# A change to a kernel

A Trainium2 kernel in raw Bass. Each change is traced through the code before it is run; then its result is given, and at the end why.

## The inputs

From the reference program:

~~~python
D_MODEL = 1024
BATCH = 1
SEQ = 512
DEPTH = 2
A_HEADS = 8
A_HEAD_DIM = 64
IDX_HEADS = 8
IDX_DIM = 64
TOPK_MAX = 256
B_HEADS = 8
Q_RANK = 256
KV_RANK = 128
NOPE_DIM = 64
ROPE_DIM = 32
V_DIM = 64
ROPE_THETA = 10000.0
NUM_BUCKETS = 32
MAX_DISTANCE = 128
D_FF = 2816
CONV_WIDTH = 3
Q_BLOCK = 128
LN_EPS = 1e-5
RMS_EPS = 1e-6
DEEPNORM_ALPHA = (2 * DEPTH) ** 0.25
DEEPNORM_BETA = (8 * DEPTH) ** -0.25
A_WIDTH = A_HEADS * A_HEAD_DIM
B_WIDTH = B_HEADS * V_DIM
SPLIT_SIZES = (A_WIDTH, A_WIDTH, A_WIDTH, IDX_HEADS * IDX_DIM, IDX_DIM, IDX_HEADS,
               Q_RANK, KV_RANK, ROPE_DIM, D_MODEL, D_MODEL)
IN_WIDTH = sum(SPLIT_SIZES)
CHUNK = 64
N_A_LAYERS = DEPTH // 2
N_B_LAYERS = DEPTH - N_A_LAYERS
RET_HEADS = 8
RET_QK_DIM = D_MODEL // RET_HEADS
RET_V_DIM = 2 * RET_QK_DIM
RET_QK_WIDTH = RET_HEADS * RET_QK_DIM
RET_WIDTH = RET_HEADS * RET_V_DIM
RET_IN_WIDTH = 2 * RET_QK_WIDTH + 2 * RET_WIDTH
DIFF_HEADS = 8
DIFF_V_DIM = 2 * DIFF_HEAD_DIM
EPS = 1e-6
def setup_inputs(seed=0):
    out = dict(first_inputs(seed))
    for name, value in second_inputs(seed + 1).items():
        if name != "x":
            out[name + "_2"] = value
    return out
def setup_inputs(seed=0):
    import zlib
    import numpy as np
    out = dict(_drawn_inputs(seed))
    spreads = {}
    factors = {'rel_bias': 8.0,
     'b_ada': 4.835,
     'q_norm_g': 8.0,
     'kv_norm_g': 8.0,
     'conv_b': 8.0,
     'kv_norm_2': 3.154,
     'lam_q2_2': 25.488,
     'lam_k2_2': 200.0,
     'sub_norm_b_2': 119.314,
     'lam_k1_2': 4.104}
    for name, (base, spread) in spreads.items():
        noise = np.random.default_rng([zlib.crc32(name.encode()), seed]).standard_normal(out[name].shape)
        drawn = base * np.exp(spread * noise) if base else spread * noise
        out[name] = jnp.asarray(drawn.astype(out[name].dtype))
    for name, factor in factors.items():
        out[name] = (out[name] * factor).astype(out[name].dtype)
    return out
~~~

## The kernel

This version passes the check below. Parts that the changes do not touch are left out, as marked.

~~~python
import math
from contextlib import ExitStack
import numpy as np
import concourse.bass as bass
from concourse import mybir
fp32 = mybir.dt.float32
fp32r = mybir.dt.float32r
bf16 = mybir.dt.bfloat16
i32 = mybir.dt.int32
ALU = mybir.AluOpType
ACT = mybir.ActivationFunctionType
P = 128
D = 1024
S = 512
DEPTH = 2
KD = D // P
NB = S // P
H = 8
HD = 64
# ... lines 20 to 22 left out
TOPK = 128
# ... lines 24 to 28 left out
LN_EPS, RMS_EPS = 1e-5, 1e-6
# ... lines 30 to 39 stand in the diff
TILE2_Q, TILE2_V, TILE2_GATE, TILE2_OUTA, TILE2_K2, TILE2_V2, TILE2_Q2, TILE2_G2, TILE2_OUTB, TILES2 = (
# ... lines 41 to 71 left out
    for at, half in ((D_RC, 64), (D_DC, 32)):
# ... lines 73 to 76 left out
    for at, half in ((D_SW1, 64), (D_SW2, 32)):
# ... lines 78 to 85 left out
def build(nc, a):
    ctx = ExitStack()
    with ctx:
        base = -(-nc.sbuf_base // 64) * 64
        def sb(name, shape, at, dt=fp32):
            return nc.alloc_sbuf_tensor_at(name, shape, dt, offset=base + int(at))
        def sem(name):
            return ctx.enter_context(nc.semaphore(name))
# ... lines 94 to 97 left out
        h_hi = sb("h_hi", [P, KD, S], 64 * KB, fp32r)
        h_lo = sb("h_lo", [P, KD, S], 80 * KB, fp32r)
        at = 96 * KB
        fixed = {}
        def keep(name, cols, dt=fp32):
# ... lines 103 to 109 left out
        par = [keep(f"par{i}", NP1) for i in range(DEPTH)]
        assert at - par_at >= 4 * S
        par2 = keep("par2", NP2)
        mod = [keep(f"mod{i}", 48) for i in range(DEPTH)]
# ... lines 114 to 121 left out
        assert at <= 109 * KB, at
# ... lines 123 to 129 stand in the diff
        kr_raw = sb("kr_raw", [P, S], 157 * KB)
# ... lines 131 to 141 left out
        qm = sb("qm", [P, H, S], 141 * KB)
# ... lines 143 to 156 stand in the diff
        silu_one = sb("silu_one", [P, 1], 205 * KB)
# ... lines 158 to 163 left out
        ln_rstd = sb("ln_rstd", [P, S], 203 * KB)
# ... lines 165 to 170 stand in the diff
        step_d = sb("step_d", [P, 32, S], 141 * KB, bf16)
# ... lines 172 to 211 left out
        banks = [ctx.enter_context(nc.psum_tensor(f"bank{i}", [P, 512], fp32)) for i in range(8)]
# ... lines 213 to 218 left out
        tile_done = sem("tile_done")
        tile_evac = sem("tile_evac")
# ... lines 221 to 223 left out
        ada_used = sem("ada_used")
        ada_step = sem("ada_step")
        ada_sum = sem("ada_sum")
        ada_mod = sem("ada_mod")
# ... lines 228 to 257 left out
        logit = sem("logit")
        exp_done = sem("exp_done")
        t_done = sem("t_done")
        pt_evac = sem("pt_evac")
        pv_done = sem("pv_done")
        o_evac = sem("o_evac")
# ... lines 264 to 269 stand in the diff
        br_sum = sem("br_sum")
# ... lines 271 to 321 left out
        def tdone(l, t):
            return TILE_PRE + l * TILES + t + 1
# ... lines 324 to 328 left out
        NU = len(units)
        def aidx(l, kind):
            return 2 * l + 1 - kind
        def beside(counts, steps):
            plan = []
            for c in counts:
                plan.append(steps[:c])
                steps = steps[c:]
            return plan
# ... lines 338 to 348 stand in the diff
        block = ctx.enter_context(nc.Block())
        @block.sync
        def _(sp):
# ... lines 352 to 360 left out
            def ada(k, ring):
                sp.wait_ge(ada_used, k - 1)
                sp.dma_start(ring[k % 2][:, :], a["w_ada"][k]).then_inc(ada_full[k % 2], 16)
            def weights(l, m, src):
                n = slot_no(l, m)
                if n >= 2:
                    sp.wait_ge(w_ready, n - 1)
                sp.dma_start(w_raw[n % 2][:, 0:src.shape[-1]], src).then_inc(w_full[n % 2], 16)
# ... lines 369 to 387 left out
                    sp.dma_start(x[:, :, :], a["x"]).then_inc(x_loaded, 16)
# ... lines 389 to 398 stand in the diff
                                sp.wait_ge(tile_done, tdone(l, -1))
                        ada(k, ada_mid)
                        k += 1
                    if m == 5:
                        sp.wait_ge(kr_ready, l + 1)
# ... lines 404 to 413 stand in the diff
                    if u < 4:
# ... lines 415 to 417 left out
                        sp.wait_ge(s_done, aidx(l, 0) * NU)
                    else:
                        sp.wait_ge(logit, U - 3)
# ... lines 421 to 429 stand in the diff
                        for s in range(2):
                            weights(l, SLOT_DOWN + 2 * f + s, a["w_down"][l, 2 * f + s])
                    if l == 0 and f < 4:
                        if f == 0:
                            sp.wait_ge(tile_done, tdone(0, TILE_DOWN - 1))
# ... lines 435 to 460 left out
        def _(pool):
# ... lines 462 to 470 left out
            def lo_loop(first, count, cols):
                with pool.Fori(0, count // 2) as it:
                    for s in range(2):
                        pool.wait_ge(w_hi_done, it * 2 + (first + s + 1))
                        lo_parts((first + s) % 2, cols)
# ... lines 476 to 490 left out
            for l in range(DEPTH):
# ... lines 492 to 495 left out
                pool.wait_ge(w_ready, n + SLOT_UKV + 1)
                for h in range(H):
                    pool.wait_ge(q_rope, H * l + h + 1)
# ... lines 499 to 505 stand in the diff
                lo_loop(n + SLOT_UP + 2, SLOT_DOWN - SLOT_UP - 2, SLOT)
                lo_loop(n + SLOT_DOWN, SLOTS - SLOT_DOWN, GSLOT)
# ... lines 508 to 525 left out
        def _(pe):
            def wait_slot(l, m):
                pe.wait_ge(w_ready, slot_no(l, m) + 1)
            def wait_bank(l, t, nbanks=4):
                pe.wait_ge(tile_evac, tdone(l, t - nbanks))
            def mm3(out, w, cols, xh, xl, first, last):
                nc.tensor.matmul(out, w[0][:, cols], xh, start=first, stop=False)
                nc.tensor.matmul(out, w[0][:, cols], xl, start=False, stop=False)
                return nc.tensor.matmul(out, w[1][:, cols], xh, start=False, stop=last)
            def split(l, m):
                r = slot_no(l, m) % 2
                return w_hi[r], w_lo[r]
            def tile(out, w, at, xh, xl, ks, k0=0, first=True, last=True):
                for k in range(ks):
                    ins = mm3(out, w, slice(at + k * P, at + (k + 1) * P), xh[:, k0 + k, :], xl[:, k0 + k, :],
                              first and k == 0, last and k == ks - 1)
                return ins
            def tiles_loop(l, m, t, slots, after_slot=None):
                n = slot_no(l, m)
                with pe.Fori(0, slots // 2) as it:
                    for s in range(2):
                        pe.wait_ge(w_ready, it * 2 + (n + s + 1))
                        for q in range(2):
                            tt = t + 2 * s + q
                            pe.wait_ge(tile_evac, it * 4 + tdone(l, tt - 4))
                            tile(banks[tt % 4][:, :], split(l, m + s), q * D, h_hi, h_lo, KD).then_inc(tile_done, 1)
                        if after_slot:
# ... lines 553 to 560 stand in the diff
# ... lines 561 to 584 left out
            ada_group(0, 4, 0, 6)
            bias_units(NB - 1, 1)
# ... lines 587 to 595 stand in the diff
                for t in range(NU + 6):
# ... lines 597 to 610 left out
                    if 2 <= t <= NU + 1:
# ... lines 612 to 615 left out
                        if U >= 2:
# ... lines 617 to 623 stand in the diff
# ... lines 624 to 635 left out
                    if kind == 0 and t >= 5 and (t - 5) % H == H - 1:
# ... lines 637 to 660 stand in the diff
            def norm_stats(l, which, f):
                k = 2 * l + which
# ... lines 663 to 691 left out
            for l in range(DEPTH):
                first_slot(l, SLOT_IDX, TILE_IDX, h_hi, h_lo, h_ready, KD * hidx(l, 0))
                for m in range(1, 4):
                    slot_tiles(l, SLOT_IDX + m, TILE_IDX + 2 * m)
                    if m == 2:
                        pe.wait_ge(kr_ready, l + 1)
                        for b in range(NB):
# ... lines 699 to 705 stand in the diff
                    pe.wait_ge(c_sqd, 3 * l + j + 1)
                    pe.wait_ge(tile_evac, tdone(l, TILE_IDX + 7))
# ... lines 708 to 711 left out
                for u, (i, p) in enumerate(PAIRS):
                    n = (i + 1) * P
# ... lines 714 to 720 stand in the diff
# ... lines 721 to 736 left out
                w = split(l, SLOT_UQ)
                wait_slot(l, SLOT_UQ)
# ... lines 739 to 749 stand in the diff
                    wait_bank(l, TILE_UK + j)
                    tile(banks[j][:, :], w, j * P, c_hi, c_lo, 1, 2).then_inc(tile_done, 1)
                for m in range(NB):
                    wait_bank(l, TILE_UV + m)
# ... lines 754 to 756 left out
# ... lines 757 to 782 stand in the diff
                                      slice(0, P), w[0][:, k * 512:(k + 1) * 512], w[1][:, k * 512:(k + 1) * 512],
                                      kk == 0, kk == KD - 1)
                        if half:
                            ins.then_inc(tile_done, 1)
# ... lines 787 to 798 stand in the diff
                norm_stats(l, 0, 1)
                for f in range(2, KD):
                    if f % 2 == 0:
                        wait_slot(l, SLOT_OUT + f // 2)
# ... lines 803 to 1009 left out
        def _(act):
# ... lines 1011 to 1016 left out
            def chain(ins):
                nonlocal n_act
                n_act += 1
                ins.then_inc(act_c, 1)
                act.wait_ge(act_c, n_act)
            def split_hi(l, m, cols=SLOT):
                n = slot_no(l, m)
                act.wait_ge(w_full[n % 2], 16 * (n // 2 + 1))
                A_(w_hi[n % 2][:, 0:cols], w_raw[n % 2][:, 0:cols], ACT.Copy).then_inc(w_hi_done, 1)
# ... lines 1026 to 1070 left out
            def evac(l, t, out, nb=4, **how):
                act.wait_ge(tile_done, tdone(l, t))
# ... lines 1073 to 1079 stand in the diff
                if kind == 1:
# ... lines 1081 to 1089 stand in the diff
                        act.wait_ge(logit, U + 1)
                        A_(L[t % 3][:, 0:n], L[t % 3][:, 0:n], ACT.Exp, bias=nmax[:, t:t + 1], scale=-1.0,
                           accum_out=esum[:, t:t + 1]).then_inc(exp_done, 1)
                    if 2 <= t <= NU + 1:
# ... lines 1094 to 1096 left out
                        act.wait_ge(t_done, U + 1)
# ... lines 1098 to 1108 stand in the diff
                k = 2 * l + which
# ... lines 1110 to 1154 left out
            for l in range(DEPTH):
# ... lines 1156 to 1199 left out
                for h in range(H):
                    act.wait_ge(tile_done, tdone(l, TILE_UQ + h))
# ... lines 1202 to 1208 stand in the diff
                    A_(km[0:64, 2 * j, :], banks[j][0:64, :], ACT.Copy)
                    A_(km[0:64, 2 * j + 1, :], banks[j][64:128, :], ACT.Copy).then_inc(tile_evac, 1)
# ... lines 1211 to 1234 stand in the diff
                        split_hi(l, SLOT_BR + f // 4 + 3)
                    if f < KD:
                        act.wait_ge(br_sum, l * KD + f + 1)
                        A_(m_hi[:, f, :], banks[f % 4][:, :], ACT.Copy).then_inc(br_hi, 1)
# ... lines 1239 to 1403 left out
        def _(dve):
# ... lines 1405 to 1408 left out
            def chain(ins):
                nonlocal n_dve
                n_dve += 1
                ins.then_inc(dve_c, 1)
                dve.wait_ge(dve_c, n_dve)
            def f32(ap):
                return ap.bitcast(fp32)
# ... lines 1416 to 1443 left out
            def ada_halves(number, count, late, part, bank):
# ... lines 1445 to 1451 stand in the diff
                        else:
                            dve.wait_ge(ada_full[s], it * 16 + 16 * (number - 3))
# ... lines 1454 to 1466 left out
            def ada_step_at(number, part, s, k):
                acc, total, w = banks[3][:, :], ada_acc[0][:, part, :], ada_mid[s][:, k * 512:(k + 1) * 512]
                c = csilu[:, 4 * s + k:4 * s + k + 1]
                if k == 0:
                    dve.wait_ge(ada_full[s], 16 * (number - 3))
                if s == 0 and k == 0:
                    ins = V.tensor_scalar(acc, w, c, None, ALU.mult)
                else:
                    if k:
                        dve.wait_ge(ada_step, number * 6 + 3 * s + k)
                    else:
                        dve.wait_ge(ada_used, number * 2 + 1)
# ... lines 1479 to 1490 stand in the diff
            ada_halves(0, 1, 0, 0, 7)
# ... lines 1492 to 1512 left out
            def logits(l, kind, t):
# ... lines 1514 to 1527 left out
                V.tensor_tensor_reduce(out=out, in0=ps, in1=mask, scale=-1.0 if kind == 0 else -MLA_SCALE, scalar=3.0e38,
                                       op0=ALU.add, op1=ALU.min, accum_out=nmax[:, t:t + 1]).then_inc(logit, 1)
            def softmax(l, kind):
                Ai = aidx(l, kind)
# ... lines 1532 to 1543 stand in the diff
# ... lines 1544 to 1549 left out
                        if kind == 0 and h == 0 and i >= 2:
                            dve.wait_ge(yt_done, Ai * NB + i - 1)
# ... lines 1552 to 1569 stand in the diff
                with dve.Fori(0, steps) as it:
                    dve.wait_ge(dve_c, it * 2 + n_dve)
                    dve.nop(nofuse=True)
                    V.max(top8[:, :], sc).then_inc(dve_c, 1)
                    dve.wait_ge(dve_c, it * 2 + (n_dve + 1))
                    dve.nop(nofuse=True)
                    V.match_replace(sc, top8[:, :], sc, TAKEN).then_inc(dve_c, 1)
                n_dve += 2 * steps
                dve.wait_ge(dve_c, n_dve)
            def topk_step(i, step):
                n = (i + 1) * P
                sc = sel[:, sel_at[i]:sel_at[i] + n]
                if step < 0:
                    chain(V.tensor_tensor(sc[:, i * P:n], sc[:, i * P:n], causal[:, 384:512], ALU.add))
                elif step < TOPK // 8:
                    chain(V.max(top8[:, :], sc))
                    chain(V.match_replace(sc, top8[:, :], sc, TAKEN))
                else:
                    chain(V.tensor_scalar(sc, sc, 0.5 * TAKEN, NEG, ALU.is_gt, ALU.mult))
# ... lines 1589 to 1624 left out
            def affine(l, which):
# ... lines 1626 to 1632 stand in the diff
            def norm_tail(l, which):
# ... lines 1634 to 1662 left out
            for l in range(DEPTH):
# ... lines 1664 to 1666 left out
                V.tensor_copy(kr_raw[64:96, :], banks[0][64:96, :]).then_inc(kr_ready, 1)
# ... lines 1668 to 1674 stand in the diff
                        dve.wait_ge(bias_stored[q], 16 * 9)
                for u, (i, p) in enumerate(PAIRS):
# ... lines 1677 to 1704 left out
                    if u == 9:
                        for j in range(3):
# ... lines 1707 to 1714 stand in the diff
# ... lines 1715 to 1721 left out
                for m in range(NB):
                    dve.wait_ge(tile_done, tdone(l, TILE_UV + m))
# ... lines 1724 to 1743 stand in the diff
# ... lines 1744 to 1927 left out
def kernel(x, c, positions, rel_bias, w_ada, b_ada, w_in, q_norm_g, w_uq, kv_norm_g, w_ukv, w_branch_a, w_branch_b,
# ... lines 1929 to 1935 left out
    def tiles(w):
        k, m = w.shape
        return np.asarray(w).reshape(k // P, P, m // P, P).transpose(2, 1, 0, 3).reshape(m // P, P, k)
    def slots(t):
        n, _, k = t.shape
        return t.reshape(n // 2, 2, P, k).transpose(0, 2, 1, 3).reshape(n // 2, P, 2 * k)
    def moving(w):
        m = w.shape[1] // 512
        return np.asarray(w).reshape(2, 4, P, m, 512).transpose(3, 0, 2, 1, 4).reshape(2 * m, P, SLOT)
    stream, par, down, ukv, ada = [], [], [], [], []
    swap = np.arange(32) ^ 16
    for l in range(DEPTH):
        w = np.asarray(w_in[l])
        at = np.cumsum([0, 512, 512, 512, 512, 64, 8, 256, 128, 32, 1024, 1024])
        qa, ka, va, iq, ik, iw, cq, ckv, kr, ga, gb = [w[:, p:q] for p, q in zip(at[:-1], at[1:])]
        uq = np.asarray(w_uq[l]).reshape(256, H, 96)
        uq = np.concatenate([uq, uq[:, :, 64:][:, :, swap]], axis=2).reshape(256, H * P)
        kv = np.asarray(w_ukv[l]).reshape(P, H, 2, 64)
        br = np.concatenate([tiles(w_branch_b[l]), tiles(w_branch_a[l])])
        br = br.reshape(4, 4, P, 512).transpose(0, 2, 1, 3).reshape(4, P, SLOT)
# ... lines 1956 to 1963 stand in the diff
        par.append(np.concatenate([
# ... lines 1965 to 1977 left out
        cols(sub_norm_b_2[0], 1), np.broadcast_to(lam, (P, 256))], axis=1)
    rel = np.asarray(rel_bias)
    before = np.concatenate([np.zeros((1, H), f), rel[:-1]])
# ... lines 1981 to 2001 left out
~~~

## The check

Each version is built for the chip and then run in the instruction-level simulator with its race detector on. The run must end, and the outputs must be finite and agree with the reference within bounds. A version can fail by a data race, a semaphore race, a deadlock, NaN or inf, wrong values, a read of memory that it has not written, or a refusal by the build. The simulator fills memory that was never written with NaN and refuses most reads of bytes that still belong to an earlier tile.

## Change 1, to the kernel above

~~~diff
--- before.py
+++ after.py
@@ -30,10 +30,10 @@
 SLOT = 2048
 GSLOT = 11 * P
 KB = 1024
-SLOT_IDX, SLOT_GA, SLOT_UQ, SLOT_UKV, SLOT_GB, SLOT_QK, SLOT_VA, SLOT_BR, SLOT_OUT, SLOT_UP, SLOT_DOWN, SLOTS = (
-    0, 4, 8, 9, 10, 14, 18, 20, 24, 28, 50, 66)
-(TILE_IDX, TILE_GA, TILE_UQ, TILE_UK, TILE_UV, TILE_GB, TILE_QK, TILE_VA, TILE_BRB, TILE_BRA, TILE_OUT, TILE_UP,
- TILE_DOWN, TILES) = (0, 8, 16, 24, 28, 32, 40, 48, 52, 60, 68, 76, 120, 128)
+SLOT_IDX, SLOT_GA, SLOT_UQ, SLOT_UKV, SLOT_QK, SLOT_VA, SLOT_GB, SLOT_BR, SLOT_OUT, SLOT_UP, SLOT_DOWN, SLOTS = (
+    0, 4, 8, 9, 10, 14, 16, 20, 24, 28, 50, 66)
+(TILE_IDX, TILE_GA, TILE_UQ, TILE_UK, TILE_UV, TILE_QK, TILE_VA, TILE_GB, TILE_BRB, TILE_BRA, TILE_OUT, TILE_UP,
+ TILE_DOWN, TILES) = (0, 8, 16, 24, 28, 32, 40, 44, 52, 60, 68, 76, 120, 128)
 HALVES = 9
 SLOT2_Q, SLOT2_V, SLOT2_GATE, SLOT2_OUTA, SLOT2_K2, SLOT2_V2, SLOT2_Q2, SLOT2_G2, SLOT2_OUTB, SLOTS2 = (
     0, 8, 16, 24, 32, 36, 40, 44, 48, 52)
@@ -123,7 +123,8 @@
         ident, ones, mean_w = ck[:, C_ID:C_ID + P], ck[:, C_ONE:C_ONE + P], ck[:, C_MEAN:C_MEAN + P]
         causal = ck[:, C_TRI:C_TRI + 512]
         ln_eps, rms_eps = ck[:, C_LNE:C_LNE + 1], ck[:, C_RMSE:C_RMSE + 1]
-        gates = sb("gates", [P, 16, S], 109 * KB)
+        gates = sb("gates", [P, KD, S], 109 * KB)
+        gates_b = sb("gates_b", [P, KD, S], 141 * KB)
         iq = sb("iq", [P, 4, S], 141 * KB)
         ik2 = sb("ik2", [P, S], 149 * KB)
         c_sq = [sb(f"c_sq{i}", [P, S], (151 + 2 * i) * KB) for i in range(3)]
@@ -143,14 +144,14 @@
         km = sb("km", [P, H, S], 157 * KB)
         vm = sb("vm", [P, NB, 512], 173 * KB)
         OM = [sb(f"OM{i}", [P, 512], (181 + 2 * i) * KB) for i in range(NB)]
-        qa = sb("qa", [P, 4, S], 141 * KB)
-        ka = sb("ka", [P, 4, S], 149 * KB)
+        qa = sb("qa", [P, 4, S], 125 * KB)
+        ka = sb("ka", [P, 4, S], 133 * KB)
         va = sb("va", [P, NB, 512], 157 * KB)
         bias_in = [sb(f"bias_in{i}", [P, S], (165 + 2 * i) * KB) for i in range(4)]
         yb_hi = sb("yb_hi", [P, 4, S], 173 * KB, fp32r)
         yb_lo = sb("yb_lo", [P, 4, S], 181 * KB, fp32r)
-        m_hi = sb("m_hi", [P, KD, S], 141 * KB, fp32r)
-        m_lo = sb("m_lo", [P, KD, S], 157 * KB, fp32r)
+        m_hi = sb("m_hi", [P, KD, S], 157 * KB, fp32r)
+        m_lo = sb("m_lo", [P, KD, S], 173 * KB, fp32r)
         u_hi = sb("u_hi", [P, KF, S], 109 * KB, fp32r)
         u_lo = sb("u_lo", [P, KF, S], 153 * KB, fp32r)
         cv = [[sb(f"cv{i}{c}", [P, S], (197 + 4 * i + 2 * c) * KB) for c in range(2)] for i in range(2)]
@@ -165,6 +166,7 @@
         ln_mean = sb("ln_mean", [P, S], 205 * KB)
         ada_early = [sb(f"ada_early{i}", [P, SLOT], (109 + 8 * i) * KB) for i in range(2)]
         ada_mid = [sb(f"ada_mid{i}", [P, SLOT], (163 + 8 * i) * KB) for i in range(2)]
+        ada_last = [sb(f"ada_last{i}", [P, SLOT], (189 + 8 * i) * KB) for i in range(2)]
         ada_late = [sb(f"ada_late{i}", [P, SLOT], (64 + 8 * i) * KB) for i in range(2)]
         ada_acc = [sb("ada_acc_early", [P, 8, 512], 125 * KB), sb("ada_acc_late", [P, 4, 512], 80 * KB)]
         step_a = [[sb(f"step_a{i}{g}", [P, S], (175 + 2 * i + g) * KB, bf16) for g in range(2)] for i in range(4)]
@@ -264,6 +266,8 @@
         yt_done = sem("yt_done")
         yt_hi = sem("yt_hi")
         yt_lo = sem("yt_lo")
+        ys_hi = sem("ys_hi")
+        ys_lo = sem("ys_lo")
         q_rope = sem("q_rope")
         q_sum = sem("q_sum")
         sig_ready = sem("sig_ready")
@@ -338,11 +342,11 @@
         PAIRS = [(i, p) for i in range(1, NB) for p in range(H // 2)]
         NI = 2 * len(PAIRS)
         gate_steps = [(t, k) for t in range(KD) for k in range(KD)]
-        BESIDE = [beside([1] * 24 + [0] * 11 + [4] * 2, [(t, k) for t in range(KD) for k in range(4)]),
+        BESIDE = [beside([3] * H + [2] * 2 * H + [1] * H, gate_steps),
                   beside([3] * H + [2] * 2 * H + [1] * H, gate_steps),
                   beside([5, 5, 6] * 4, gate_steps)]
         BESIDE.append([[(1 + s // KD, s % KD) for s in range(4 * u, 4 * u + 4)] for u in range(14)])
-        BESIDE_TILE, BESIDE_LAST = (TILE_BRB, TILE_GB, TILE_GA, TILE2_G2), (3, KD - 1, KD - 1, KD - 1)
+        BESIDE_TILE, BESIDE_LAST = (TILE_GB, TILE_QK, TILE_GA, TILE2_G2), (KD - 1, KD - 1, KD - 1, KD - 1)
         def ended(kind, u):
             return next((t for t, k in BESIDE[kind][u] if k == BESIDE_LAST[kind]), None) if 0 <= u < len(BESIDE[kind]) else None
         LOADS = 16 * 7
@@ -389,10 +393,10 @@
             for l in range(DEPTH):
                 ws = a["w_stream"][l]
                 k = 24 * l + 8
-                for m in range(SLOT_IDX, SLOT_GB + 1):
+                for m in range(SLOT_IDX, SLOT_QK + 1):
                     if l or m >= 2:
                         weights(l, m, a["w_ukv"][l] if m == SLOT_UKV else ws[m - (m > SLOT_UKV)])
-                    for _ in range((0, 2, 0, 1, 2, 3, 1, 2, 2, 2, 1)[m]):
+                    for _ in range((0, 2, 0, 1, 2, 1, 1, 1, 1, 1, 0)[m]):
                         if k == 24 * l + 8:
                             sp.wait_ge(bias_mm, 4 + 8 * NB)
                             if l:
@@ -404,10 +408,10 @@
                         for r in (64, 80):
                             sp.dma_start(kr_swap[r:r + 16, :], kr_raw[144 - r:160 - r, :]).then_inc(kr_swapped, 16)
                 sp.wait_ge(kr_turned, l + 1)
-                sp.wait_ge(ada_used, 2 * (12 * l + 12))
+                sp.wait_ge(ada_used, 2 * (12 * l + 9))
                 for h in range(H):
                     sp.dma_start(km[64:96, h, :], rope[0:32, 0:S]).then_inc(kr_stored, 16)
-                for m in range(SLOT_GB + 1, SLOT_BR):
+                for m in range(SLOT_QK + 1, SLOT_GB + 2):
                     weights(l, m, ws[m - 1])
                 for u, (i, h) in enumerate(units):
                     U = aidx(l, 0) * NU + u
@@ -421,9 +425,17 @@
                     n = (i + 1) * P
                     sp.dma_start(bias_in[u % 4][:, 0:n], bias_dram[h, i * P:(i + 1) * P, 0:n]
                                  ).then_inc(bias_full[u % 4], 16)
-                    if u in (3, 5, 7, 12):
-                        m = SLOT_BR + (3, 5, 7, 12).index(u)
+                    if u in (4, 9, 17, 25):
+                        m = SLOT_GB + 2 + (4, 9, 17, 25).index(u)
                         weights(l, m, ws[m - 1])
+                for m in range(SLOT_BR + 2, SLOT_OUT):
+                    if m == SLOT_BR + 2:
+                        sp.wait_ge(yt_done, NB * (aidx(l, 0) + 1))
+                        for k in range(24 * l + 18, 24 * l + 20):
+                            ada(k, ada_last)
+                    weights(l, m, ws[m - 1])
+                    for k in range(24 * l + 20 + 2 * (m - SLOT_BR - 2), 24 * l + 22 + 2 * (m - SLOT_BR - 2)):
+                        ada(k, ada_last)
                 weights_loop(l, SLOT_OUT, SLOT_DOWN - SLOT_OUT, ws, SLOT_OUT - 1)
                 for f in range(KD + 1):
                     if f < KD:
@@ -499,7 +511,7 @@
                     nc.gpsimd.tensor_tensor(qm[64:96, h, :], q_cos[h % 2][64:96, :], q_sin[h % 2][64:96, :], ALU.add
                                             ).then_inc(q_sum, 1)
                 pool.wait_ge(q_sum, H * (l + 1))
-                lo_loop(n + SLOT_GB, SLOT_UP - SLOT_GB, SLOT)
+                lo_loop(n + SLOT_QK, SLOT_UP - SLOT_QK, SLOT)
                 lo(n + SLOT_UP)
                 norm_sub(l, 0)
                 lo(n + SLOT_UP + 1)
@@ -553,8 +565,10 @@
                             after_slot(it, s)
             def ada_group(first, halves, late, bank):
                 pe.wait_ge(ada_used, 2 * (first + halves))
+                part = first % 12 - 4 if first % 12 else 0
                 for j in range(4 * halves):
-                    ins = nc.tensor.matmul(banks[bank][:, j:j + 1], ada_acc[late][:, j // 4, (j % 4) * P:(j % 4 + 1) * P],
+                    ins = nc.tensor.matmul(banks[bank][:, j:j + 1],
+                                           ada_acc[late][:, part + j // 4, (j % 4) * P:(j % 4 + 1) * P],
                                            ones[:, 0:1], start=True, stop=True)
                 ins.then_inc(ada_sum, 1)
             pe.sem_inc(tile_done, TILE_PRE)
@@ -587,9 +601,9 @@
             def attention(l, kind):
                 A = aidx(l, kind)
                 q, kk, v = (qa, ka, va) if kind == 0 else (qm, km, vm)
-                pe.wait_ge(tile_evac, tdone(l, TILE_VA - 1 if kind == 0 else TILE_UV - 1))
+                pe.wait_ge(tile_evac, tdone(l, (TILE_VA if kind == 0 else TILE_UV) - 1))
                 if kind == 0:
-                    pe.wait_ge(yt_lo, NB * A)
+                    pe.wait_ge(yt_lo, NB * (l + 1))
                 else:
                     pe.wait_ge(idx_acc, NI * (l + 1))
                     pe.wait_ge(kr_stored, 16 * H * (l + 1))
@@ -617,7 +631,7 @@
                             pe.wait_ge(pt_evac, U - 1)
                         if u < 2:
                             pe.wait_ge(tile_evac, tdone(l, (TILE_VA if kind == 0 else TILE_UV) + 2 + u))
-                            pe.wait_ge(ada_mod, 2 * l + 2)
+                            pe.wait_ge(ada_mod, 3 * l + 2)
                         for b in range(i + 1):
                             ins = nc.tensor.transpose(banks[6 + u % 2][:, b * P:(b + 1) * P],
                                                       L[u % 3][:, b * P:(b + 1) * P], ident)
@@ -637,24 +651,20 @@
                         i = (t - 5) // H
                         pe.wait_ge(o_evac, A * NU + H * (i + 1))
                         if i:
-                            pe.wait_ge(yt_lo, A * NB + i)
+                            pe.wait_ge(yt_hi, A * NB + i)
                         for j in range(4):
                             ins = nc.tensor.transpose(banks[2][:, j * P:(j + 1) * P], O[i % 2][:, j * P:(j + 1) * P],
                                                       ident)
                         ins.then_inc(yt_done, 1)
                     for tt, k in BESIDE[kind][t] if t < len(BESIDE[kind]) else ():
-                        if kind == 0:
-                            m, cols = SLOT_BR + tt // 4, slice((tt % 4) * 512 + k * P, (tt % 4) * 512 + (k + 1) * P)
-                            bank, xh, xl = 3, yb_hi, yb_lo
-                        else:
-                            m, cols = SLOT_GB + tt // 2, slice((tt % 2) * D + k * P, (tt % 2) * D + (k + 1) * P)
-                            bank, xh, xl = 2 + tt % 2, h_hi, h_lo
+                        m = (SLOT_QK if kind else SLOT_GB) + tt // 2
+                        cols = slice((tt % 2) * D + k * P, (tt % 2) * D + (k + 1) * P)
                         if k == 0:
                             wait_slot(l, m)
                             wait_bank(l, BESIDE_TILE[kind] + tt, 1 + kind)
-                        ins = mm3(banks[bank][:, :], split(l, m), cols, xh[:, k, :], xl[:, k, :],
-                                  k == 0, k == BESIDE_LAST[kind])
-                        if k == BESIDE_LAST[kind]:
+                        ins = mm3(banks[2 + tt % 2 if kind else 3][:, :], split(l, m), cols, h_hi[:, k, :], h_lo[:, k, :],
+                                  k == 0, k == KD - 1)
+                        if k == KD - 1:
                             ins.then_inc(tile_done, 1)
             def stat(w, bank, src, f, first=0):
                 return nc.tensor.matmul(banks[bank][:, :], w, src, start=(f == first), stop=(f == KD - 1))
@@ -699,7 +709,7 @@
                             ins = nc.tensor.transpose(banks[4][:, b * H:(b + 1) * H], iw_row[:, b * P:(b + 1) * P],
                                                       ident[0:H, 0:H])
                         ins.then_inc(iw_done, 1)
-                pe.wait_ge(ada_mod, 2 * l + 1)
+                pe.wait_ge(ada_mod, 3 * l + 1)
                 pe.wait_ge(iw_ready, l + 1)
                 pe.wait_ge(tile_evac, tdone(l, TILE_IDX + 4))
                 def c_squares(j):
@@ -714,7 +724,7 @@
                     if u >= 2:
                         pe.wait_ge(idx_acc, NI * l + 2 * (u - 1))
                     if u == 1:
-                        pe.wait_ge(ada_used, 2 * (12 * l + 8))
+                        pe.wait_ge(ada_used, 2 * (12 * l + 7))
                     for c in range(2):
                         rows = slice(c * HD, (c + 1) * HD)
                         nc.tensor.matmul(banks[4 + 2 * (u % 2) + c][:, 0:n], iq[rows, p, i * P:(i + 1) * P], ik2[rows, 0:n],
@@ -739,11 +749,11 @@
                 for h in range(H):
                     wait_bank(l, TILE_UQ + h, 2 if h < 2 else 4)
                     if h == 3:
-                        pe.wait_ge(ada_used, 2 * (12 * l + 12))
+                        pe.wait_ge(ada_used, 2 * (12 * l + 9))
                     tile(banks[h % 4][:, :], w, h * 2 * P, c_hi, c_lo, 2).then_inc(tile_done, 1)
                     if h == 3:
                         pe.wait_ge(idx_acc, NI * (l + 1))
-                        ada_group(12 * l + 4, 8, 0, 7)
+                        ada_group(12 * l + 4, 5, 0, 7)
                 w = split(l, SLOT_UKV)
                 wait_slot(l, SLOT_UKV)
                 for j in range(4):
@@ -757,26 +767,17 @@
                 A = aidx(l, 1)
                 pe.wait_ge(logit, NU * (A + 1))
                 pe.wait_ge(pt_evac, NU * (A + 1))
-                for tt in range(8):
-                    t, m = TILE_QK + tt, SLOT_QK + tt // 2
-                    if tt % 2 == 0:
-                        wait_slot(l, m)
-                    if tt >= 4:
-                        wait_bank(l, t)
-                    tile(banks[4 + tt % 4][:, :], split(l, m), (tt % 2) * D, h_hi, h_lo, KD).then_inc(tile_done, 1)
-                    if tt == 0:
+                for half in range(2):
+                    w = split(l, SLOT_VA + half)
+                    wait_slot(l, SLOT_VA + half)
+                    if half:
                         pe.wait_ge(o_evac, NU * (A + 1))
-                        pe.wait_ge(tile_evac, tdone(l, TILE_QK - 1))
+                        pe.wait_ge(tile_evac, tdone(l, TILE_VA - 1))
                         for i in range(NB):
                             for j in range(4):
                                 ins = nc.tensor.transpose(banks[i][:, j * P:(j + 1) * P], OM[i][:, j * P:(j + 1) * P], ident)
                             ins.then_inc(yt_done, 1)
-                for half in range(2):
-                    w = split(l, SLOT_VA + half)
-                    wait_slot(l, SLOT_VA + half)
                     for m in range(NB):
-                        if half == 0:
-                            wait_bank(l, TILE_VA + m)
                         for k in range(4):
                             kk = 4 * half + k
                             ins = mm3(banks[4 + m][:, :], (h_hi[:, kk, m * P:(m + 1) * P], h_lo[:, kk, m * P:(m + 1) * P]),
@@ -787,12 +788,24 @@
                     if half == 0:
                         ins.then_inc(half_done, 1)
                 attention(l, 0)
-                pe.wait_ge(o_evac, NU * (aidx(l, 0) + 1))
-                pe.wait_ge(yt_lo, NB * (aidx(l, 0) + 1))
+                pe.wait_ge(logit, NU * (aidx(l, 0) + 1))
+                pe.wait_ge(pt_evac, NU * (aidx(l, 0) + 1))
+                for f in range(KD):
+                    if f % 4 == 0:
+                        wait_slot(l, SLOT_BR + f // 4)
+                    if f >= 4:
+                        wait_bank(l, TILE_BRB + f)
+                    tile(banks[4 + f % 4][:, :], split(l, SLOT_BR + f // 4), (f % 4) * 512, yb_hi, yb_lo, 4
+                         ).then_inc(tile_done, 1)
                 for f in range(KD):
                     m = SLOT_BR + 2 + f // 4
                     if f % 4 == 0:
                         wait_slot(l, m)
+                    if f == 0:
+                        pe.wait_ge(ys_lo, 4 * (l + 1))
+                    if f == 3:
+                        pe.wait_ge(tile_evac, tdone(l, TILE_BRB + 6))
+                        ada_group(12 * l + 9, 3, 0, 6)
                     wait_bank(l, TILE_BRA + f)
                     tile(banks[f % 4][:, :], split(l, m), (f % 4) * 512, h_hi, h_lo, 4).then_inc(tile_done, 1)
                 first_slot(l, SLOT_OUT, TILE_OUT, m_hi, m_lo, tile_evac, tdone(l, TILE_BRA) - 1, 2)
@@ -1073,7 +1086,7 @@
                 return A_(out, banks[t % nb][:, :], how.pop("func", ACT.Copy), **how)
             def outputs(kind, Ai, i, bank):
                 act.wait_ge(yt_done, Ai * NB + i + 1)
-                out = h_hi[:, 0:4, i * P:(i + 1) * P] if kind == 0 else yb_hi[:, :, i * P:(i + 1) * P]
+                out = (yb_hi if kind else qa)[:, :, i * P:(i + 1) * P]
                 A_(out, bank[:, :].rearrange("p (j q) -> p j q", j=4), ACT.Copy).then_inc(yt_hi, 1)
             def softmax(l, kind):
                 Ai = aidx(l, kind)
@@ -1081,9 +1094,13 @@
                     act.wait_ge(q_sum, H * (l + 1))
                 for t in range(NU + 8):
                     tt = ended(kind, t - 1)
-                    if kind == 1 and tt is not None:
-                        act.wait_ge(tile_done, tdone(l, TILE_GB + tt))
-                        A_(gates[:, KD + tt, :], banks[2 + tt % 2][:, :], ACT.Copy).then_inc(tile_evac, 1)
+                    if tt is not None:
+                        act.wait_ge(tile_done, tdone(l, BESIDE_TILE[kind] + tt))
+                        if kind:
+                            out, scale = (qa[:, tt, :], HD ** -0.5) if tt < 4 else (ka[:, tt - 4, :], 1.0)
+                            A_(out, banks[2 + tt % 2][:, :], ACT.Copy, scale=scale).then_inc(tile_evac, 1)
+                        else:
+                            A_(gates_b[:, tt, :], banks[3][:, :], ACT.Copy).then_inc(tile_evac, 1)
                     if t < NU:
                         U = Ai * NU + t
                         n = (units[t][0] + 1) * P
@@ -1098,11 +1115,8 @@
                         if U >= 2:
                             act.wait_ge(pv_done, U - 1)
                         A_(PT[u % 2][:, 0:n], banks[6 + u % 2][:, 0:n], ACT.Copy).then_inc(pt_evac, 1)
-                    if kind == 1 and tt is not None and tt % 2:
-                        split_hi(l, SLOT_GB + tt // 2 + 2)
-                    if kind == 0 and tt is not None and tt % 4 == 3:
-                        act.wait_ge(tile_done, tdone(l, TILE_BRB + tt))
-                        split_hi(l, SLOT_BR + tt // 4 + 2)
+                    if tt is not None and tt % 2:
+                        split_hi(l, (SLOT_QK if kind else SLOT_GB) + tt // 2 + 2)
                     if kind == 0 and t >= 6 and (t - 6) % H == H - 1:
                         outputs(kind, Ai, (t - 6) // H, banks[2])
             def norm_tile(l, which, t, f, split_after=None):
@@ -1202,7 +1216,7 @@
                     act.wait_ge(q_rope, H * l + h + 1)
                     A_(qm[0:64, h, :], banks[h % 4][0:64, :], ACT.Copy).then_inc(tile_evac, 1)
                 split_hi(l, SLOT_UQ + 2)
-                act.wait_ge(ada_used, 2 * (12 * l + 12))
+                act.wait_ge(ada_used, 2 * (12 * l + 9))
                 act.wait_ge(kr_turned, l + 1)
                 for j in range(4):
                     act.wait_ge(tile_done, tdone(l, TILE_UK + j))
@@ -1211,24 +1225,24 @@
                 act.wait_ge(tile_done, tdone(l, TILE_UV + 3))
                 split_hi(l, SLOT_UKV + 2)
                 softmax(l, 1)
-                act.wait_ge(tile_evac, tdone(l, TILE_GB + 7))
-                for tt in range(8):
-                    A_(gates[:, KD + tt, :], gates[:, KD + tt, :], ACT.Sigmoid).then_inc(sig_ready, 1)
-                    act.wait_ge(tile_done, tdone(l, TILE_QK + tt))
-                    out, scale = (qa[:, tt, :], HD ** -0.5) if tt < 4 else (ka[:, tt - 4, :], 1.0)
-                    A_(out, banks[4 + tt % 4][:, :], ACT.Copy, scale=scale).then_inc(tile_evac, 1)
-                    if tt % 2:
-                        split_hi(l, SLOT_QK + tt // 2 + 2)
-                    if tt == 1:
-                        for i in range(NB):
-                            outputs(1, aidx(l, 1), i, banks[i])
                 act.wait_ge(half_done, HALVES * l + 1)
                 split_hi(l, SLOT_VA + 2)
+                for i in range(NB):
+                    outputs(1, aidx(l, 1), i, banks[i])
                 for m in range(NB):
                     act.wait_ge(tile_done, tdone(l, TILE_VA + m))
                     A_(va[:, m, :], banks[4 + m][:, :], ACT.Copy).then_inc(tile_evac, 1)
                 split_hi(l, SLOT_VA + 3)
                 softmax(l, 0)
+                act.wait_ge(tile_evac, tdone(l, TILE_GB + 7))
+                act.wait_ge(yt_hi, NB * (aidx(l, 0) + 1))
+                for f in range(KD):
+                    A_(gates_b[:, f, :], gates_b[:, f, :], ACT.Sigmoid).then_inc(sig_ready, 1)
+                    if f < 4:
+                        A_(h_hi[:, f, :], qa[:, f, :], ACT.Copy).then_inc(ys_hi, 1)
+                    if f % 4 == 3:
+                        act.wait_ge(tile_done, tdone(l, TILE_BRB + f))
+                        split_hi(l, SLOT_BR + f // 4 + 2)
                 for f in range(KD + 1):
                     if f in (4, KD):
                         act.wait_ge(tile_done, tdone(l, TILE_BRA + f - 1))
@@ -1445,7 +1459,7 @@
                 acc = banks[bank][:, :]
                 with dve.Fori(0, count) as it:
                     total = ada_acc[late][:, bass.ds(it + part, 1), :].rearrange("p o s -> p (o s)")
-                    ring = ada_late if late else ada_early if number < 4 else ada_mid
+                    ring = ada_late if late else ada_early if number < 4 else ada_last if number % 12 >= 9 else ada_mid
                     for s in range(2):
                         if number < 4:
                             dve.wait_ge(ada_first[s], it * 16 + 16 * (number + 1))
@@ -1479,12 +1493,12 @@
                     ins = V.scalar_tensor_tensor(total if s and k == 3 else acc, w, c, acc, ALU.mult, ALU.add)
                 ins.then_inc(ada_step if k < 3 else ada_used, 1)
             def ada_take(l, group):
-                dve.wait_ge(ada_sum, 2 * l + group + 1)
-                cols = slice(16, 48) if group else slice(0, 16)
-                chain(V.tensor_tensor(mod[l][:, cols], banks[6 + group][:, 0:cols.stop - cols.start], par[l][:, cols], ALU.add))
-                first = 32 if group else 8
-                V.tensor_scalar(mod[l][:, first:first + 8], mod[l][:, first:first + 8], 1.0, None, ALU.add
-                                ).then_inc(ada_mod, 1)
+                dve.wait_ge(ada_sum, 3 * l + group + 1)
+                cols = (slice(0, 16), slice(16, 36), slice(36, 48))[group]
+                chain(V.tensor_tensor(mod[l][:, cols], banks[(6, 7, 6)[group]][:, 0:cols.stop - cols.start], par[l][:, cols],
+                                      ALU.add))
+                ones_at = (slice(8, 16), slice(32, 36), slice(36, 40))[group]
+                V.tensor_scalar(mod[l][:, ones_at], mod[l][:, ones_at], 1.0, None, ALU.add).then_inc(ada_mod, 1)
             dve.wait_ge(c_ready, 1)
             steps(0)
             steps(1)
@@ -1532,12 +1546,6 @@
                 if kind == 1:
                     dve.wait_ge(q_sum, H * (l + 1))
                 for t in range(NU + 8):
-                    tt = ended(kind, t - 1)
-                    if kind == 0 and tt is not None:
-                        dve.wait_ge(tile_done, tdone(l, TILE_BRB + tt))
-                        dve.wait_ge(sig_ready, KD * l + tt + 1)
-                        V.tensor_tensor(gates[:, KD + tt, :], gates[:, KD + tt, :], banks[3][:, :], ALU.mult
-                                        ).then_inc(tile_evac, 1)
                     if t < NU:
                         logits(l, kind, t)
                     if 3 <= t <= NU + 2:
@@ -1552,18 +1560,19 @@
                         o = OM[i] if kind == 1 else O[i % 2]
                         V.tensor_scalar(o[:, h * HD:(h + 1) * HD], banks[u % 2][:, 0:HD], rsum[:, u:u + 1], None,
                                         ALU.mult).then_inc(o_evac, 1)
-                    if kind == 1 and t < NU:
-                        rest = range(-1, TOPK // 8 + 1)
-                        for e in rest[len(rest) * t // NU:len(rest) * (t + 1) // NU]:
-                            topk_step(1, e)
-                    if kind == 0 and t >= 6 and (t - 6) % H == H - 1:
-                        outputs(kind, Ai, (t - 6) // H, banks[2])
-            def outputs(kind, Ai, i, bank):
-                dve.wait_ge(yt_hi, Ai * NB + i + 1)
-                hi, lo = (h_hi[:, 0:4], h_lo[:, 0:4]) if kind == 0 else (yb_hi, yb_lo)
+                    if t < (NU if kind else 2 * H):
+                        rest = [(i, e) for i in ((1, 2) if kind else (3,)) for e in range(-1, TOPK // 8 + 1)]
+                        if kind:
+                            rest = rest[:18 + AHEAD]
+                        n = NU if kind else 2 * H
+                        for i, e in rest[len(rest) * t // n:len(rest) * (t + 1) // n]:
+                            topk_step(i, e)
+            def outputs(l, i):
+                dve.wait_ge(yt_hi, aidx(l, 1) * NB + i + 1)
                 at = (slice(None), slice(0, 4), slice(i * P, (i + 1) * P))
-                V.tensor_tensor(lo[at], bank[:, :].rearrange("p (j q) -> p j q", j=4), f32(hi[at]), ALU.subtract
+                V.tensor_tensor(yb_lo[at], banks[i][:, :].rearrange("p (j q) -> p j q", j=4), f32(yb_hi[at]), ALU.subtract
                                 ).then_inc(yt_lo, 1)
+            AHEAD = 7
             def topk_loop(i, steps):
                 nonlocal n_dve
                 sc = sel[:, sel_at[i]:sel_at[i] + (i + 1) * P]
@@ -1626,7 +1635,7 @@
                 k = 2 * l + which
                 g, b = (P_LN1G, P_LN1B) if which == 0 else (P_LN2G, P_LN2B)
                 m, at = (mod[l], 24) if which == 0 else (mod[l + 1], 0)
-                dve.wait_ge(ada_mod, k + 2)
+                dve.wait_ge(ada_mod, 3 * l + 3 + which)
                 V.tensor_tensor(ln_gb[:, 0:8], par[l][:, g:g + 8], m[:, at + 8:at + 16], ALU.mult)
                 chain(V.tensor_tensor(ln_gb[:, 8:16], par[l][:, b:b + 8], m[:, at + 8:at + 16], ALU.mult))
                 V.tensor_tensor(ln_gb[:, 8:16], ln_gb[:, 8:16], m[:, at:at + 8], ALU.add).then_inc(gb_ready, 1)
@@ -1668,7 +1677,6 @@
                 ada_halves(12 * l + 6, 1, 0, 2, 7)
                 dve.wait_ge(iw_done, l + 1)
                 V.tensor_scalar(iw_tok[:, :], banks[4][:, 0:32], H ** -0.5, None, ALU.mult).then_inc(iw_ready, 1)
-                ada_halves(12 * l + 7, 1, 0, 3, 7)
                 dve.wait_ge(iw_ready, l + 1)
                 if l == 0:
                     for q in range(4):
@@ -1707,8 +1715,8 @@
                             dve.wait_ge(c_hid, 3 * l + j + 1)
                             V.tensor_tensor(c_lo[:, j, :], c_raw[:, j, :], f32(c_hi[:, j, :]), ALU.subtract
                                             ).then_inc(c_done, 1)
-                    for e in range(32 * u // len(PAIRS), 32 * (u + 1) // len(PAIRS)):
-                        ada_step_at(12 * l + 8 + e // 8, 4 + e // 8, e % 8 // 4, e % 4)
+                    for e in range(16 * u // len(PAIRS), 16 * (u + 1) // len(PAIRS)):
+                        ada_step_at(12 * l + 7 + e // 8, 3 + e // 8, e % 8 // 4, e % 4)
                 dve.wait_ge(idx_acc, NI * (l + 1))
                 for h in range(H):
                     dve.wait_ge(tile_done, tdone(l, TILE_UQ + h))
@@ -1724,20 +1732,29 @@
                     dve.wait_ge(tile_evac, tdone(l, TILE_UV + m - 1))
                     V.tensor_copy(vm[:, m, :], banks[m][:, :]).then_inc(tile_evac, 1)
                 softmax(l, 1)
-                for i in (2, 3):
-                    topk_step(i, -1)
-                    topk_loop(i, TOPK // 8)
-                    topk_step(i, TOPK // 8)
+                topk_loop(2, TOPK // 8 + 1 - AHEAD)
+                topk_step(2, TOPK // 8)
                 dve.wait_ge(yt_done, NB * (aidx(l, 1) + 1))
                 for i in range(NB):
-                    outputs(1, aidx(l, 1), i, banks[i])
+                    outputs(l, i)
                 softmax(l, 0)
+                for f in range(KD):
+                    dve.wait_ge(tile_done, tdone(l, TILE_BRB + f))
+                    dve.wait_ge(sig_ready, KD * l + f + 1)
+                    V.tensor_tensor(gates_b[:, f, :], gates_b[:, f, :], banks[4 + f % 4][:, :], ALU.mult).then_inc(tile_evac, 1)
+                    if f < 4:
+                        dve.wait_ge(ys_hi, 4 * l + f + 1)
+                        V.tensor_tensor(h_lo[:, f, :], qa[:, f, :], f32(h_hi[:, f, :]), ALU.subtract).then_inc(ys_lo, 1)
+                    if f in (3, 5, 7):
+                        ada_halves(12 * l + 9 + (f - 3) // 2, 1, 0, 5 + (f - 3) // 2, 3)
                 for f in range(KD + 1):
                     if f < KD:
                         dve.wait_ge(tile_done, tdone(l, TILE_BRA + f))
                         b = banks[f % 4][:, :]
                         chain(V.tensor_tensor(b, b, gates[:, f, :], ALU.mult))
-                        V.tensor_tensor(b, b, gates[:, KD + f, :], ALU.add).then_inc(br_sum, 1)
+                        V.tensor_tensor(b, b, gates_b[:, f, :], ALU.add).then_inc(br_sum, 1)
+                    if f == 5:
+                        ada_take(l, 2)
                     if f:
                         dve.wait_ge(br_hi, l * KD + f)
                         V.tensor_tensor(m_lo[:, f - 1, :], banks[(f - 1) % 4][:, :], f32(m_hi[:, f - 1, :]), ALU.subtract
@@ -1956,8 +1973,8 @@
         up = np.asarray(w_up[l]).reshape(D, 2, KF, P).transpose(0, 2, 1, 3).reshape(D, 2 * FF)
         stream.append(np.concatenate([
             slots(tiles(np.concatenate([iq, ik, kr, iw, np.zeros((D, 24), f), cq, ckv], axis=1))), slots(tiles(ga)),
-            tiles(uq).transpose(1, 0, 2).reshape(1, P, SLOT), slots(tiles(gb)),
-            slots(tiles(np.concatenate([qa, ka], axis=1))), moving(va), br, slots(tiles(w_out[l])), slots(tiles(up))]))
+            tiles(uq).transpose(1, 0, 2).reshape(1, P, SLOT), slots(tiles(np.concatenate([qa, ka], axis=1))), moving(va),
+            slots(tiles(gb)), br, slots(tiles(w_out[l])), slots(tiles(up))]))
         ukv.append(np.concatenate([kv[:, :, 0].reshape(P, 512), kv[:, :, 1].reshape(P, 512)], axis=1))
         down.append(tiles(w_down[l]).reshape(KD, P, 2, GSLOT).transpose(0, 2, 1, 3).reshape(2 * KD, P, GSLOT))
         ada.append(np.asarray(w_ada[l]).reshape(2, 4, P, 12, 512).transpose(3, 0, 2, 1, 4).reshape(24, P, SLOT))
~~~

### Trace

1. Diff order.
- Slots: QK 10–13, VA 14–15, GB 16–19. Tiles: QK 32, VA 40, GB 44, BRB 52.
- Buffers: `gates` halves; `gates_b` at 141 KB; `qa`/`ka` move to 125/133; `m_hi`/`m_lo` to 157/173; `ada_last` at 189–205.
- New semaphores `ys_hi`, `ys_lo`.
- `BESIDE[0]` now carries GB, `BESIDE[1]` QK.
- SP: ten `ada` loads early, six late; new weight points.
- Pool: `lo_loop` starts at QK.
- PE: `part` in `ada_group`, new waits, VA right after attention 1, BRB after attention 0, a third `ada_group` in bank 6.
- ACT: QK and GB evacuations move, y goes through `qa`, sigmoid comes late.
- DVE: three `ada_take` groups, top-k spread out, BRB products and halves 9–11 after softmax 0.
- Host: stream order.

2. Numbering. The stream becomes idx, ga, uq, qk, va, gb, br. With `ws[m - (m > SLOT_UKV)]`, slot 10 is the first QK slot and slot 16 the first GB slot. `lo_loop(n + SLOT_QK, SLOT_UP - SLOT_QK)` has 18 slots, even. The host order agrees.

3. Splits and loads. ACT splits 10 and 11 after UQ and UKV; `SLOT_QK + tt // 2 + 2` gives 12–15; VA gives 16, 17; `SLOT_GB + tt // 2 + 2` gives 18–21; the BRB loop gives 22, 23. SP loads 11–17, then 18, 19, 20, 21 at u = 4, 9, 17, 25, then 22, 23. Each slot appears once and in order. Could a load block the bias rows that drive it? At u=17 slot 20 needs slot 18 ready. GB tile 1 ends at step 15, unit 5, so ACT splits 18 at t=6, and its load stood at u=4. At u=25 slot 21 needs 19, split at t=12 and loaded at u=9. No cycle.

4. Early ada counts. `(0,2,0,1,2,1,1,1,1,1,0)` sums to 10, k = 8..17 relative to 24l, halves 4–8. Load 12 comes at m=4 and 13 at m=5, before the `kr_ready` wait, so half 6 can run. Load 16 waits for 15 uses, reached within half 7, in the index pairs; GA slot 7 is already loaded by then. Load 17 follows slot 9, which needs slot 7 ready, split after GA tile 3 around u=5, while DVE needs load 17 at e=12, u=9. This progresses.

5. Late ada counts. Half 9 waits `ada_full[s]` at 16*6; k = 8,10,...,18 are six loads of one parity. Agrees. SP issues 18, 19, slot 22, 20, 21, slot 23, 22, 23. Load 21 needs 20 uses, from DVE f=3; load 23 needs 22, from f=5. DVE f=3 needs BRB tile 3 and `sig_ready` 4, both before ACT's split of 22. PE's BRB tile 7 needs only the evacuation of tile 3, which DVE issues before half 9. Is there a cycle through slot 23? ACT splits it at f=7 after BRB tile 7, and slot 23 waits only for slot 21 and load 21. Closed.

6. Bank 3 under halves 9–11. The last GB tile there is evacuated by ACT, which waits `tile_evac` for GB+7 before its first `sig_ready`; DVE waits `sig_ready`. The next PE writer is BRA f=3, behind `ada_group(12 * l + 9, 3, 0, 6)`, whose `ada_used` wait is `2*(12l+12)`. All three halves have ended.

7. Bank 6 for that group. BRB tile 6 used it; `tile_evac, tdone(l, TILE_BRB + 6)` precedes. DVE takes 12 columns at BRA f=5, before `m_lo` chunk 5, and the OUT product needs later `m_lo` chunks. The reader therefore precedes the PE stream that passes OUT.

8. `ada_acc` parts. First=4 gives part 0 with five halves; first=9 gives part 5, bytes 135–141 KB, over `ka`. Does PE still read `ka`? DVE passed every attention 0 logit. `qa` holds y at 125–133, disjoint. First=0 or 12 gives part 0. QK evacuation over parts 0–4 follows PE's group 1 read, through `tile_done`.

9. `ada_mod` counts: group 1 is 3l+2 (columns 16–36, five halves), group 2 is 3l+3 (36–48). `affine(l,0)` waits 3l+3, `affine(l,1)` waits 3l+4, the next layer's group 0. The ones go to 32–36 and 36–40. Any count in left-out lines is not visible and is not guessed.

10. y path. ACT writes `qa` block i after `yt_done`, and queries of block i are finished by then. PE rewrites bank 2 only after `yt_hi, A * NB + i`, now the sole reader. ACT waits all `yt_hi`, then copies `qa` to `h_hi`; GB evacuation through tile 7 proves PE has finished reading `h_hi`. DVE waits `ys_hi` before reading `qa`/`h_hi` and writing `h_lo`; PE waits `ys_lo, 4*(l+1)`. This also orders banks 0–2, since DVE has finished softmax and ACT its copies out of bank 2.

11. Branch b. `yb_lo` overlays `OM`; DVE waits all four `yt_done`. `yb_hi` overlays `vm`, whose PV reads are proved by `o_evac`. PE waits `yt_lo, NB*(l+1)`, which is now four per layer: agrees. This also frees banks 0–3 for attention 0. VA in banks 4–7 starts behind `logit` and `pt_evac`; the transposes behind `o_evac` and the QK evacuations.

12. Remaining overlays. `gates_b` over `qm`: the first GB evacuation follows attention 1. `m_hi` covers `va` and `bias_in`, both read out. `m_lo` covers `yb`; DVE waits BRA tile 0, after BRB on PE, and the Trainium skill's TensorE page says matmuls complete in program order. `ada_last` starts after the last `yt_done`, hence after all attention work; `u_lo` and `cv` share 189–205, written after OUT.

13. Top-k. Kind 1 takes 18 steps of block 1, then 7 of block 2 (e = -1..5, six rounds). `topk_loop(2, 10)` makes 16, then the final step. Kind 0 runs 18 steps of block 3 in t < 16; the first use is unit 24. Rebinding `i` and `n` ends each trip, and `i` is recomputed. `AHEAD` is bound before the call.

14. Operands. DVE and ACT write PSUM only as fp32, as the skill's PSUM page asks; GpSimd gets no PSUM operand; the scratch in bank 3 has one PSUM tensor input with an SBUF weight.

15. Weighing: no printed line leaves a fault. The riskiest new access is DVE's use of bank 3 for halves 9–11 amid the branch tiles, closed by `sig_ready` before and by the `ada_used` wait in `ada_group` after. A pass is expected, with doubt only over unseen waits and overlays.

Verdict before the run: it passes the check (chance of passing: 82 in 100).

### Result

The version passed the check. It also gave the right result on a Trainium2 chip.

## Why change 1 passed

A near version failed with a data race:

~~~text
RaceCondition: Single-core race (core 0)
WRITE(h_hi_56) without proper synchronization with prior op READ(h_hi_56) which is PE instruction #1556, but this WRITE is only synchronized with PE instructions through #1551.
Prior Instruction I-3601 :  PE Matmult out=[dt.float32@bank3_set:[[512, 128], [1, 512]]] in=[dt.float32r@h_hi_56_set+1024:[[4096, 128], [1, 512]], dt.float32r@w_lo0_54_set+256:[[2048, 128], [1, 128]]] start_tensor_calc=False stop_tensor_calc=False tile_size=(128, 128) tile_position=(0, 0) 
[cut]
~~~

From that version to this one (the hunks that bear on the fault; 8 others are left out):

~~~diff
--- before.py
+++ after.py
@@ -796,11 +798,13 @@
                     tile(banks[4 + f % 4][:, :], split(l, SLOT_BR + f // 4), (f % 4) * 512, yb_hi, yb_lo, 4
                          ).then_inc(tile_done, 1)
-                ada_group(12 * l + 9, 3, 0, 2)
                 for f in range(KD):
                     m = SLOT_BR + 2 + f // 4
                     if f % 4 == 0:
                         wait_slot(l, m)
-                    if f == 2:
-                        pe.wait_ge(ada_mod, 3 * l + 3)
+                    if f == 0:
+                        pe.wait_ge(ys_lo, 4 * (l + 1))
+                    if f == 3:
+                        pe.wait_ge(tile_evac, tdone(l, TILE_BRB + 6))
+                        ada_group(12 * l + 9, 3, 0, 6)
                     wait_bank(l, TILE_BRA + f)
                     tile(banks[f % 4][:, :], split(l, m), (f % 4) * 512, h_hi, h_lo, 4).then_inc(tile_done, 1)
@@ -1083,5 +1087,5 @@
             def outputs(kind, Ai, i, bank):
                 act.wait_ge(yt_done, Ai * NB + i + 1)
-                out = h_hi[:, 0:4, i * P:(i + 1) * P] if kind == 0 else yb_hi[:, :, i * P:(i + 1) * P]
+                out = (yb_hi if kind else qa)[:, :, i * P:(i + 1) * P]
                 A_(out, bank[:, :].rearrange("p (j q) -> p j q", j=4), ACT.Copy).then_inc(yt_hi, 1)
             def softmax(l, kind):
@@ -1232,6 +1236,9 @@
                 softmax(l, 0)
                 act.wait_ge(tile_evac, tdone(l, TILE_GB + 7))
+                act.wait_ge(yt_hi, NB * (aidx(l, 0) + 1))
                 for f in range(KD):
                     A_(gates_b[:, f, :], gates_b[:, f, :], ACT.Sigmoid).then_inc(sig_ready, 1)
+                    if f < 4:
+                        A_(h_hi[:, f, :], qa[:, f, :], ACT.Copy).then_inc(ys_hi, 1)
                     if f % 4 == 3:
                         act.wait_ge(tile_done, tdone(l, TILE_BRB + f))
@@ -1561,11 +1568,8 @@
                         for i, e in rest[len(rest) * t // n:len(rest) * (t + 1) // n]:
                             topk_step(i, e)
-                    if kind == 0 and t >= 6 and (t - 6) % H == H - 1:
-                        outputs(kind, Ai, (t - 6) // H, banks[2])
-            def outputs(kind, Ai, i, bank):
-                dve.wait_ge(yt_hi, Ai * NB + i + 1)
-                hi, lo = (h_hi[:, 0:4], h_lo[:, 0:4]) if kind == 0 else (yb_hi, yb_lo)
+            def outputs(l, i):
+                dve.wait_ge(yt_hi, aidx(l, 1) * NB + i + 1)
                 at = (slice(None), slice(0, 4), slice(i * P, (i + 1) * P))
-                V.tensor_tensor(lo[at], bank[:, :].rearrange("p (j q) -> p j q", j=4), f32(hi[at]), ALU.subtract
+                V.tensor_tensor(yb_lo[at], banks[i][:, :].rearrange("p (j q) -> p j q", j=4), f32(yb_hi[at]), ALU.subtract
                                 ).then_inc(yt_lo, 1)
             AHEAD = 7
@@ -1739,7 +1743,9 @@
                     dve.wait_ge(sig_ready, KD * l + f + 1)
                     V.tensor_tensor(gates_b[:, f, :], gates_b[:, f, :], banks[4 + f % 4][:, :], ALU.mult).then_inc(tile_evac, 1)
-                    if f in (0, 2, 4):
-                        ada_halves(12 * l + 9 + f // 2, 1, 0, 5 + f // 2, 3)
-                ada_take(l, 2)
+                    if f < 4:
+                        dve.wait_ge(ys_hi, 4 * l + f + 1)
+                        V.tensor_tensor(h_lo[:, f, :], qa[:, f, :], f32(h_hi[:, f, :]), ALU.subtract).then_inc(ys_lo, 1)
+                    if f in (3, 5, 7):
+                        ada_halves(12 * l + 9 + (f - 3) // 2, 1, 0, 5 + (f - 3) // 2, 3)
                 for f in range(KD + 1):
                     if f < KD:
~~~

The easiest place to break is the y of attention 0, which ends in `h_hi[:, 0:4]` while the GB gate products running beside that attention still read all of `h_hi`. `BESIDE[0]` spreads 64 steps over units 0 to 31. PE transposes the first y block at t = 12, when it has issued 32 steps and 32 remain; ACT stores that block in its own step t = 13.

The near version's `outputs` wrote `h_hi[:, 0:4, i * P:(i + 1) * P]` right after `yt_done`, which orders ACT only behind the transposes. Its message names a write to `h_hi_56` against PE read #1556, with PE ordered only through #1551. The read is a matmul into bank 3 at `h_hi` + 1024, which is k = 2, with a `w_lo0` weight: a GB step. The writer's engine is cut off; in the printed lines of that version, ACT's copy in `outputs` is the write of `h_hi` that runs beside the GB steps.

In this version `outputs` writes `qa`, whose block i queries are spent. The copy into `h_hi` stands behind `act.wait_ge(tile_evac, tdone(l, TILE_GB + 7))`, so every GB matmul has ended. DVE writes `h_lo` only after `ys_hi`, and PE reads both after `ys_lo`. The rule, a write must be ordered behind all earlier reads of its bytes, comes from the message; the order itself comes from the code.

The trace in hindsight. The forecast was right. Step 10 decided it: it saw y parked in `qa`, the wait for GB tile 7 before the copy to `h_hi`, and the `ys_hi`/`ys_lo` chain. Step 15 ranked DVE's use of bank 3 as riskiest; the near run broke at the access of step 10 instead. Recounts agree: 18 slots, ten early loads, six loads of each parity at half 9, 18 + 7 top-k steps. Step 4's split of slot 7 and step 12's buffers and later writers at 189 to 205 KB rest partly on left-out lines; the passing run and the chip result settle those doubts for this version.

To carry over. When matrix work is moved beside a phase whose result is stored over that work's input, check that the store waits for the last moved matmul, and not merely for the phase's own result.
